# A change to a kernel

A Trainium2 kernel in raw Bass. Each change is traced through the code before it is run; then its result is given, and at the end why.

## The inputs

From the reference program:

~~~python
D_MODEL = 2048
BATCH = 1
SEQ = 512
DEPTH = 1
N_Q_HEADS = 32
N_KV_HEADS = 4
HEAD_DIM = 64
Q_PER_KV = N_Q_HEADS // N_KV_HEADS
WINDOW = 128
BLOCK = 128
ATTN_WIDTH = N_Q_HEADS * HEAD_DIM
KV_WIDTH = N_KV_HEADS * HEAD_DIM
CONV_WIDTH = D_MODEL
CONV_K = 3
N_BRANCHES = 2
Q_OFF = 0
K_OFF = Q_OFF + ATTN_WIDTH
V_OFF = K_OFF + KV_WIDTH
CB_OFF = V_OFF + KV_WIDTH
CC_OFF = CB_OFF + CONV_WIDTH
CH_OFF = CC_OFF + CONV_WIDTH
G_OFF = CH_OFF + CONV_WIDTH
IN_WIDTH = G_OFF + N_BRANCHES * D_MODEL
PEER_HEADS = 8
PEER_N_KEYS = 128
PEER_N_EXPERTS = PEER_N_KEYS * PEER_N_KEYS
PEER_TOPK = 16
PEER_QDIM = 256
PEER_HALF = PEER_QDIM // 2
PEER_CHUNK = 128
LN_EPS = 1e-5
ALPHA = (2.0 * DEPTH) ** 0.25
BETA = (8.0 * DEPTH) ** -0.25
kernel_name = "hybrid_swa_sink_shortconv_peer_deepnorm"
_drawn_inputs = setup_inputs
def setup_inputs(seed: int = 0) -> dict:
    key = jax.random.key(seed)
    ks = jax.random.split(key, 17)
    f32 = jnp.float32
    nrm = lambda k, shape, scale: jax.random.normal(k, shape, f32) * scale
    x = jax.random.normal(ks[0], (BATCH, SEQ, D_MODEL), f32)
    w_in = nrm(ks[1], (DEPTH, D_MODEL, IN_WIDTH), D_MODEL ** -0.5)
    b_gate = nrm(ks[2], (DEPTH, N_BRANCHES * D_MODEL), 0.02)
    sinks = nrm(ks[3], (DEPTH, N_Q_HEADS), 0.5)
    conv_w = nrm(ks[4], (DEPTH, CONV_K, CONV_WIDTH), CONV_K ** -0.5)
    w_attn_out = nrm(ks[5], (DEPTH, ATTN_WIDTH, D_MODEL), ATTN_WIDTH ** -0.5)
    w_conv_out = nrm(ks[6], (DEPTH, CONV_WIDTH, D_MODEL), CONV_WIDTH ** -0.5)
    w_o = nrm(ks[7], (DEPTH, D_MODEL, D_MODEL), BETA * D_MODEL ** -0.5)
    ln1_g = 1.0 + nrm(ks[8], (DEPTH, D_MODEL), 0.02)
    ln1_b = nrm(ks[9], (DEPTH, D_MODEL), 0.02)
    peer_w_q = nrm(ks[10], (DEPTH, D_MODEL, PEER_HEADS * PEER_QDIM), D_MODEL ** -0.5)
    peer_sub_keys = nrm(ks[11], (DEPTH, PEER_HEADS, 2, PEER_N_KEYS, PEER_HALF), PEER_HALF ** -0.5)
    peer_u = nrm(ks[12], (DEPTH, PEER_N_EXPERTS, D_MODEL), D_MODEL ** -0.5)
    peer_v = nrm(ks[13], (DEPTH, PEER_N_EXPERTS, D_MODEL), BETA)
    ln2_g = 1.0 + nrm(ks[14], (DEPTH, D_MODEL), 0.02)
    ln2_b = nrm(ks[15], (DEPTH, D_MODEL), 0.02)
    return {"x": x, "w_in": w_in, "b_gate": b_gate, "sinks": sinks, "conv_w": conv_w,
            "w_attn_out": w_attn_out, "w_conv_out": w_conv_out, "w_o": w_o,
            "ln1_g": ln1_g, "ln1_b": ln1_b, "peer_w_q": peer_w_q, "peer_sub_keys": peer_sub_keys,
            "peer_u": peer_u, "peer_v": peer_v, "ln2_g": ln2_g, "ln2_b": ln2_b}
def setup_inputs(seed=0):
    import zlib
    import numpy as np
    out = dict(_drawn_inputs(seed))
    spreads = {}
    factors = {'b_gate': 4.781, 'sinks': 8.0, 'ln2_g': 2.788, 'ln2_b': 2.75}
    for name, (base, spread) in spreads.items():
        noise = np.random.default_rng([zlib.crc32(name.encode()), seed]).standard_normal(out[name].shape)
        drawn = base * np.exp(spread * noise) if base else spread * noise
        out[name] = __import__('jax').numpy.asarray(drawn.astype(out[name].dtype))
    for name, factor in factors.items():
        out[name] = (out[name] * factor).astype(out[name].dtype)
    return out
~~~

## The kernel

This version passes the check below. Parts that the changes do not touch are left out, as marked.

~~~python
import concourse.bass as bass
from concourse import mybir
from contextlib import ExitStack
F32 = mybir.dt.float32
F32R = mybir.dt.float32r
U32 = mybir.dt.uint32
ALU = mybir.AluOpType
ACT = mybir.ActivationFunctionType
AX = mybir.AxisListType
P = 128
D = 2048
SEQ = 512
HALF = 256
TILES = HALF // P
HALVES = SEQ // HALF
KT = D // P
HD = 64
HEADS = 32
KV_HEADS = 4
EPS = 1e-5
ALPHA = 2.0 ** 0.25
NEG = -1e30
LOWEST = -3.4e38
UC = 256
K_OFF = HEADS * HD
V_OFF = K_OFF + KV_HEADS * HD
CB_OFF = V_OFF + KV_HEADS * HD
CC_OFF = CB_OFF + D
CH_OFF = CC_OFF + D
G_OFF = CH_OFF + D
ORDER = (0, 2, 1, 3)
U_K = 0
U_V = 2
U_Q = 3
U_GA = 11
U_CONV = 27
U_GC = 51
U_OUT = 67
U_PQ = 75
UNITS = 83
PH = 8
NK = 128
TOPK = 16
SLOTS = PH * TOPK
ROWS = 2 * SLOTS
RING = 4
OVERLAP = True
START = 32
def build(nc, x, w_in, b_gate, sinks, conv_w, w_attn_out, w_conv_out, w_o, ln1_g, ln1_b,
          peer_w_q, peer_sub_keys, peer_u, peer_v, ln2_g, ln2_b, out):
    ctx = ExitStack()
    with ctx:
        def sb(name, shape, dt=F32):
            return ctx.enter_context(nc.sbuf_tensor(name, shape, dt))
        def over(tensor_at, name, shape):
            return nc.alloc_sbuf_tensor_at(name, shape, F32R, offset=tensor_at)
        def at(name, shape):
            t = sb(name, shape)
            return t, nc.sbuf_base - 4 * shape[1] * (shape[2] if len(shape) > 2 else 1)
        def sem(name):
            return ctx.enter_context(nc.semaphore(name))
# ... lines 62 to 65 left out
        mT = sb("mT", [P, KT, HALF])
# ... lines 67 to 69 left out
        ln2, ln2_at = at("ln2", [P, 2, D])
# ... lines 71 to 90 left out
        bst = sb("bst", [P, TILES, 4, 6])
        mv = sb("mv", [P, TILES, 2])
        sd = sb("sd", [P, TILES])
        rstd = sb("rstd", [P, TILES])
        bst2 = sb("bst2", [P, 4, 6])
        mv2 = sb("mv2", [P, 2])
        sd2 = sb("sd2", [P, 1])
        rstd2 = sb("rstd2", [P, 1])
# ... lines 99 to 107 left out
        act_hi = over(xT_at, "act_hi", [P, KT, HALF])
        act_lo = over(ln2_at, "act_lo", [P, KT, HALF])
        br_hi = over(aT_at, "br_hi", [P, KT, HALF])
        br_lo = over(cT_at, "br_lo", [P, KT, HALF])
        w_hi = [over(row_at[c], f"w_hi{c}", [P, KT, P]) for c in range(2)]
        w_lo = [over(row_at[2 + c], f"w_lo{c}", [P, KT, P]) for c in range(2)]
        def by_k(n):
            return n == U_V or U_OUT <= n < U_PQ
        def unit_half(n, c):
            if by_k(n):
                return wbuf[n % 2][:, c * KT // 2:(c + 1) * KT // 2, :]
            return wbuf[n % 2][:, :, c * P:(c + 1) * P]
        def part_of(n, w):
            return w[:, :, :].rearrange("p (k a) q -> p k (a q)", a=2) if by_k(n) else w[:, :, :]
        mflat = mT[:, :, :].rearrange("p k t -> p (k t)")
        def scratch(at, n):
            return mflat[:, at:at + n]
# ... lines 125 to 145 left out
        ln1 = aT[:, :, :].rearrange("p k t -> p (k t)").rearrange("p (a d) -> p a d", a=2)
        h1 = cT[:, :, :].rearrange("p k t -> p (k t)").rearrange("p (t d) -> p t d", t=TILES)
        hs = [h0[:, :, :], h1]
        dense_ps = [ctx.enter_context(nc.psum_tensor(f"dense_ps{i}", [P, 2, HALF], F32)) for i in range(4)]
        score_ps = [ctx.enter_context(nc.psum_tensor(f"score_ps{i}", [P, 2, 2 * P], F32)) for i in range(2)]
        oT_ps = ctx.enter_context(nc.psum_tensor("oT_ps", [P, 2 * P], F32))
        o_ps = ctx.enter_context(nc.psum_tensor("o_ps", [P, 4, HD], F32))
        w_ready = [sem(f"w_ready{i}") for i in range(2)]
        k_ready = [sem(f"k_ready{u}") for u in range(2)]
        w_hi_ready = sem("w_hi_ready")
        w_lo_ready = sem("w_lo_ready")
        half_used = sem("half_used")
        tr_lo = sem("tr_lo")
        m_hi = sem("m_hi")
        m_lo = sem("m_lo")
        br_split = sem("br_split")
        ln2_in = sem("ln2_in")
# ... lines 163 to 192 left out
        gate_step = sem("gate_step")
        out_step = sem("out_step")
        stats_step = sem("stats_step")
        sd_ready = sem("sd_ready")
        ln_step = sem("ln_step")
        h_ready = sem("h_ready")
# ... lines 199 to 204 left out
        expert_ready = sem("expert_ready")
# ... lines 206 to 211 left out
        fin_step = sem("fin_step")
        sd2_ready = sem("sd2_ready")
        out_sent = sem("out_sent")
        went_on = sem("went_on")
        CONV_STEPS = (9, 7)
# ... lines 217 to 234 left out
            def load(n, slot, src, col, b):
                if b:
                    sp.wait_ge(dense_ready, n - 1)
                else:
                    sp.wait_ge(w_lo_ready, n * 2 - 2)
                sp.sem_inc(went_on, 1)
                sp.dma_start(wbuf[slot][:, :, :], src[:, :, bass.ds(col, UC)]).then_inc(w_ready[slot], 16)
# ... lines 242 to 286 left out
        def _(pool):
# ... lines 288 to 294 left out
            pool.affine_select(out=mask[:, :, :], in_=mask[:, :, :], compare_op=ALU.is_gt, fill=NEG,
                               base=0, pattern=[[0, 2], [1, 2 * P]], channel_multiplier=-1).then_inc(masks_ok, 1)
            pool.wait_ge(masks_ok, 5)
            pool.affine_select(out=mask[:, :, :], in_=mask[:, :, :], compare_op=ALU.is_ge, fill=NEG,
                               base=P, pattern=[[0, 2], [-1, 2 * P]], channel_multiplier=1).then_inc(masks_ok, 1)
            pool.wait_ge(masks_ok, 6)
            pool.memset(mask[:, 0, 0:P], NEG).then_inc(masks_ok, 1)
            for t in range(HALVES * TILES):
                b = t // TILES
                if t % TILES == 0:
                    pool.wait_ge(expert_ready, 2 * (b + 1))
                for part, tab in ((0, u_tab), (1, v_tab)):
                    row0 = t * ROWS + part * SLOTS
                    with pool.Fori(0, 4) as i:
                        for c in range(2):
                            pool.wait_ge(row_used, 32 * i + (row0 - 16 + 16 * c + START))
                            nc.gpsimd.tensor_copy(cols[:, c, :], expert[:, b, t % TILES, bass.ds(i * 32 + 16 * c, 16)]
                                                  ).then_inc(cols_ready, 1)
# ... lines 313 to 322 left out
        def _(act):
            def move_setup():
                act.wait_ge(setup_ready, 1)
                act.activation(vecs[:, :], oT_ps[:, 0:80], ACT.Copy).then_inc(setup_done, 1)
                for q in range(4):
                    act.wait_ge(setup_ready, 2 + q)
                    act.activation(skT[:, 4 * q:4 * q + 4, :].rearrange("p g n -> p (g n)"),
                                   dense_ps[q][:, :, :].rearrange("p c t -> p (c t)"), ACT.Copy).then_inc(setup_done, 1)
            def move_transposes(call):
                for r in range(8):
                    act.wait_ge(tr_ready, 8 * call + r + 1)
                    act.activation((xT if call > 1 else act_hi)[:, 2 * r:2 * r + 2, :].rearrange("p k t -> p (k t)"),
                                   score_ps[r % 2][:, :, :].rearrange("p k t -> p (k t)"), ACT.Copy).then_inc(tr_done, 1)
            def split_hi(n, c, per=0, i=0):
                if n >= UNITS:
                    return
                if n < 2:
                    act.wait_ge(k_ready[n], 64)
                elif c == 0:
                    act.wait_ge(w_ready[n % 2], (8 * per) * i + 16 * (n // 2))
                if n and c == 0:
                    act.wait_ge(half_used, per * i + n)
                if n and c == 1:
                    act.wait_ge(dense_ready, per * i + n)
                act.activation(part_of(n, w_hi[c]), unit_half(n, c), ACT.Copy).then_inc(w_hi_ready, 1)
            def peer_tile(t, stage_of):
                if "u" in stage_of:
                    act.wait_ge(row_used, ROWS * t + SLOTS + START)
                    act.activation(gelu[:, :], dots[:, :], ACT.Gelu).then_inc(gelu_ready, 1)
                    if t:
                        act.wait_ge(out_sent, 16 * t)
                    act.activation(y[:, :], hs[t // TILES][:, t % TILES, :], ACT.Copy, scale=ALPHA).then_inc(y_init, 1)
                if "v" in stage_of:
                    act.wait_ge(fin_step, 9 * t + 5)
                    act.activation(sd2[:, :], mv2[:, 1:2], ACT.Sqrt, bias=eps[:, :]).then_inc(sd2_ready, 1)
                    act.wait_ge(fin_step, 9 * (t + 1))
                    act.dma_start(out_v[:, t, :], y[:, :]).then_inc(out_sent, 16)
            move_setup()
            for b in range(HALVES):
# ... lines 362 to 398 left out
                with act.Fori(0, 2) as i:
                    for u in range(4):
# ... lines 401 to 407 left out
                        for t in range(TILES):
# ... lines 409 to 422 left out
                            act.activation((br_hi if first else aT)[:, bass.ds(8 * i + 2 * u, 2), t * P:(t + 1) * P],
                                           oT_ps[:, :].rearrange("p (c t) -> p c t", c=2), ACT.Copy).then_inc(aT_done, 1)
                if with_rows:
                    peer_tile(0, "u")
                def gate_units(base, group, bias, i, ahead=True):
                    for c in range(4):
                        n = n0 + base + c
                        act.wait_ge(dense_ready, 4 * i + (n + 1))
                        act.wait_ge(gate_step, group(c // 2, i))
                        if c % 2 == 0:
                            for ct in range(2):
                                last = act.activation(stage[n % 4][:, ct, :], dense_ps[n % 4][:, ct, :], ACT.Sigmoid,
                                                      bias=vecs[:, bass.ds(4 * i + (bias + c + ct), 1)])
                            last.then_inc(dense_out, 1)
                        else:
                            act.activation(stage[n % 4][:, :, :], dense_ps[n % 4][:, :, :], ACT.Copy
                                           ).then_inc(dense_out, 1)
                        if first:
                            split_hi(n + 1, 1, 4, i)
                            if c < 3 or ahead:
                                split_hi(n + 2, 0, 4, i)
                with act.Fori(0, 4) as i:
                    gate_units(U_GA, lambda g, i: 2 * i + (24 * b + g - 1 + START), 0, i)
                act.wait_ge(gate_step, 24 * b + 8 + START)
                with act.Fori(0, 2) as i:
                    for c in range(12):
# ... lines 449 to 462 left out
                if with_rows:
                    peer_tile(1, "u")
                act.wait_ge(gate_step, 24 * (b + 1) + START)
                if first:
                    for r in range(8):
                        act.activation(act_hi[:, 2 * r:2 * r + 2, :], mT[:, 2 * r:2 * r + 2, :], ACT.Copy).then_inc(m_hi, 1)
                    split_hi(U_OUT + 1, 0)
                for part in range(2):
                    for c in range(4):
# ... lines 472 to 514 left out
        def _(pe):
# ... lines 516 to 523 left out
            def transposes(call, src):
                for r in range(8):
                    if 8 * call + r >= 2:
                        if call < 2 or (call == 2 and r < 2):
                            pe.wait_ge(tr_lo, 8 * call + r - 1)
                        else:
                            pe.wait_ge(tr_done, 8 * call + r - 1)
                    for k in range(2):
                        for t in range(TILES):
                            last = nc.tensor.transpose(score_ps[r % 2][:, k, t * P:(t + 1) * P],
                                                       src[:, t, (2 * r + k) * P:(2 * r + k + 1) * P], ident[:, :])
                    last.then_inc(tr_ready, 1)
            def mm_T(n, src, c, k0=0, k1=KT):
                for k in range(k0, k1):
                    last = nc.tensor.matmul(dense_ps[n % 4][:, c, :], wbuf[n % 2][:, k, c * P:(c + 1) * P],
                                            src[:, k, :], start=(k == 0), stop=(k == KT - 1))
                return last
            def begin(n, per, i):
                if n >= UNITS:
                    pe.wait_ge(w_ready[n % 2], (8 * per) * i + 16 * (n // 2 - 1))
                if n >= 4:
                    pe.wait_ge(dense_out, per * i + (n - 3))
            def passes(out, w, x, k, opens=True, closes=True):
                first, last = opens and k == 0, closes and k == KT - 1
                nc.tensor.matmul(out, w[0](k), x[0](k), start=first, stop=False)
                nc.tensor.matmul(out, w[0](k), x[1](k), start=False, stop=False)
                return nc.tensor.matmul(out, w[1](k), x[0](k), start=False, stop=last)
# ... lines 551 to 566 left out
            def unit_T(n, src, per=0, i=0):
                begin(n, per, i)
                half_T(n, src, 0, per, i)
                half_T(n, src, 1, per, i)
            def unit_tokens(n, src, per=0, i=0):
                begin(n, per, i)
                if n < UNITS:
                    for c in range(2):
                        pe.wait_ge(w_lo_ready, (2 * per) * i + (2 * n + c + 1))
                        for t in range(TILES):
                            tok = slice(t * P, (t + 1) * P)
                            for k in range(c * KT // 2, (c + 1) * KT // 2):
                                last = passes(dense_ps[n % 4][:, t, :],
                                              [lambda k: src[0][:, k, tok], lambda k: src[1][:, k, tok]],
                                              [lambda k: part_of(n, w_hi[c])[:, k - c * KT // 2, :],
                                               lambda k: part_of(n, w_lo[c])[:, k - c * KT // 2, :]], k,
                                              opens=t == 0, closes=t == TILES - 1)
                        last.then_inc(dense_ready if c else half_used, 1)
                    return
                for t in range(TILES):
                    for k in range(KT):
                        last = nc.tensor.matmul(dense_ps[n % 4][:, t, :], src[:, k, t * P:(t + 1) * P],
                                                wbuf[n % 2][:, k, :], start=(k == 0), stop=(k == KT - 1))
                last.then_inc(dense_ready, 1)
            for b in range(HALVES):
# ... lines 592 to 677 left out
                if not b:
                    pe.wait_ge(m_lo, 8)
                with pe.Fori(0, 2) as i:
                    for c in range(4):
                        unit_tokens(n0 + U_OUT + c, acts if not b else mT, 4, i)
                pe.wait_ge(h_ready, TILES * (b + 1))
                transposes(2 * b + 1, hs[b])
                pe.wait_ge(tr_done, 16 * b + 16)
                if not b:
# ... lines 687 to 700 left out
        def _(dve):
            V = nc.vector
            class Rows:
                def __init__(self, on, t, part, per, i, base=0):
                    self.on, self.t, self.part, self.per, self.i, self.at = on, t, part, per, i, base
                def use(self, count):
                    if not self.on:
                        return
                    t, per, i = self.t, self.per, self.i
                    for _ in range(count):
                        slot = self.at % RING
                        g = t * ROWS + self.part * SLOTS + self.at
                        dve.wait_ge(row_in[slot], (16 * per // RING) * i + 16 * (g // RING + 1))
                        col = per * i + self.at
                        if self.part == 0:
                            V.scalar_tensor_tensor(out=row[slot][:, :], in0=row[slot][:, :], scalar=1.0,
                                                   in1=hs[t // TILES][:, t % TILES, :], op0=ALU.mult, op1=ALU.mult,
                                                   accum_out=dots[:, bass.ds(col, 1)]).then_inc(row_used, 1)
                        else:
                            dve.wait_ge(row_used, per * i + (g + START))
                            V.scalar_tensor_tensor(out=y[:, :], in0=row[slot][:, :], scalar=wgt[:, bass.ds(col, 1)],
                                                   in1=y[:, :], op0=ALU.mult, op1=ALU.add).then_inc(row_used, 1)
                        self.at += 1
            def weigh(t):
                dve.wait_ge(gelu_ready, t + 1)
                V.tensor_tensor(wgt[:, :], gelu[:, :], gate[:, t // TILES, t % TILES, :], ALU.mult).then_inc(wgt_ready, 1)
                dve.wait_ge(wgt_ready, t + 1)
                dve.wait_ge(y_init, t + 1)
            def finish_tile(t):
                f = 9 * t
                dve.wait_ge(row_used, ROWS * (t + 1) + START)
                for c in range(4):
                    V.bn_stats(bst2[:, c, :], y[:, c * 512:(c + 1) * 512]).then_inc(fin_step, 1)
                dve.wait_ge(fin_step, f + 4)
                V.bn_aggr(mv2[:, :], bst2[:, :, :].rearrange("p c s -> p (c s)")).then_inc(fin_step, 1)
                dve.wait_ge(sd2_ready, t + 1)
                V.reciprocal(rstd2[:, :], sd2[:, :]).then_inc(fin_step, 1)
                dve.wait_ge(fin_step, f + 6)
                V.tensor_scalar(y[:, :], y[:, :], mv2[:, 0:1], rstd2[:, :], ALU.subtract, ALU.mult).then_inc(fin_step, 1)
                dve.wait_ge(fin_step, f + 7)
                dve.wait_ge(ln2_in, 32)
                V.tensor_tensor(y[:, :], y[:, :], ln2[:, 0, :], ALU.mult).then_inc(fin_step, 1)
                dve.wait_ge(fin_step, f + 8)
                V.tensor_tensor(y[:, :], y[:, :], ln2[:, 1, :], ALU.add).then_inc(fin_step, 1)
            for count in (masked, exp_done, pT_copied, attn_ready, aT_done, oT_ready, conv_step, gate_step, out_step,
                          pick_step, ks_out, row_used, br_split):
                dve.sem_inc(count, START)
# ... lines 748 to 757 left out
            def split_lo(q, per=0, i=0):
                n, c = q // 2, q % 2
                if n >= UNITS:
                    return
                dve.wait_ge(w_hi_ready, (2 * per) * i + (q + 1))
                V.tensor_tensor(part_of(n, w_lo[c]), unit_half(n, c), part_of(n, w_hi[c]).bitcast(F32), ALU.subtract
                                ).then_inc(w_lo_ready, 1)
            def split_transposes(call):
                for r in range(8):
                    blk = slice(2 * r, 2 * r + 2)
                    dve.wait_ge(tr_done, 8 * call + r + 1)
                    V.tensor_tensor(act_lo[:, blk, :], score_ps[r % 2][:, :, :],
                                    act_hi[:, blk, :].bitcast(F32), ALU.subtract).then_inc(tr_lo, 1)
            for b in range(HALVES):
# ... lines 772 to 774 left out
                    split_transposes(0)
                    for q in range(9):
                        split_lo(q)
                with dve.Fori(0, 2) as i:
                    rows = Rows(rows_on, 0, 0, 64, i)
                    for u in range(4):
                        for t in range(TILES):
                            s = 16 * b + 2 * u + t
                            for at, h in enumerate(ORDER):
# ... lines 784 to 787 left out
                                                       in1=mask[:, 1 if b or t else 0, :], scale=-(HD ** -0.5),
                                                       scalar=3.0e38, op0=ALU.add, op1=ALU.min,
                                                       accum_out=nmax[:, h:h + 1]).then_inc(masked, 1)
                                rows.use(2)
                            dve.wait_ge(masked, 32 * i + (4 * (s + 1) + START))
                            heads = bass.ds(16 * i + 4 * u, 4)
                            V.tensor_tensor(nmx[:, :], nmax[:, :], nsink[:, heads], ALU.min).then_inc(nmax_ready, 1)
                            dve.wait_ge(nmax_ready, 8 * i + (s + 1))
                            V.tensor_tensor(sarg[:, :], nmx[:, :], sink[:, heads], ALU.add).then_inc(sarg_ready, 1)
                            dve.wait_ge(esink_ready, 8 * i + (s + 1))
                            V.tensor_tensor(den[:, :], rowsum[:, :], esink[:, :], ALU.add).then_inc(den_ready, 1)
                            dve.wait_ge(den_ready, 8 * i + (s + 1))
                            V.reciprocal(rden[:, :], den[:, :]).then_inc(rden_ready, 1)
                            if first:
                                split_lo(2 * (UNITS * b + U_Q + u + 1) + t + 1, 4, i)
                            dve.wait_ge(rden_ready, 8 * i + (s + 1))
                            dve.wait_ge(o_ready, 8 * i + (s + 1))
                            dve.wait_ge(oT_ready, 8 * i + (s + START))
                            V.tensor_tensor(attn.rearrange("p (h d) -> p h d", h=4),
                                            o_ps[:, :, :],
                                            rden[:, :].unsqueeze(2).to_broadcast([P, 4, HD]), ALU.mult
                                            ).then_inc(attn_ready, 1)
                            if first:
                                to = (slice(None), bass.ds(8 * i + 2 * u, 2), slice(t * P, (t + 1) * P))
                                dve.wait_ge(aT_done, 8 * i + (s + 1 + START))
                                V.tensor_tensor(br_lo[to], oT_ps[:, :].rearrange("p (c t) -> p c t", c=2),
                                                br_hi[to].bitcast(F32), ALU.subtract).then_inc(br_split, 1)
                if rows_on:
                    weigh(0)
# ... lines 817 to 832 left out
                with dve.Fori(0, 2) as i:
                    rows = Rows(rows_on, 0, 1, 40, i, base=48)
                    for c in range(4):
# ... lines 836 to 839 left out
                        def step(k):
                            dve.wait_ge(conv_step, (4 * cs) * i + (f + k + START))
# ... lines 842 to 876 left out
                        else:
                            V.tensor_tensor(cT[:, ch, :], sC[:, :, :], sB[:, :, :], ALU.mult).then_inc(conv_step, 1)
                        rows.use(6)
                if rows_on:
                    finish_tile(0)
                def conv_gates(i, part=0):
                    rows = Rows(rows_on, 1, 0, 32, i)
                    for g in range(2):
                        n = UNITS * b + U_GC + 12 * part + 2 * g
                        if first:
                            split_lo(2 * n + 3, 4, i)
                            split_lo(2 * n + 4, 4, i)
                        rows.use(8)
                        dve.wait_ge(dense_out, 4 * i + (n + 2))
                        V.tensor_tensor(stage[n % 4][:, :, :], stage[n % 4][:, :, :],
                                        stage[(n + 1) % 4][:, :, :], ALU.mult).then_inc(gate_step, 1)
                        dve.wait_ge(gate_step, 4 * i + (24 * b + 8 + 12 * part + 2 * g + 1 + START))
                        to = mT[:, bass.ds(4 * i + (12 * part + 2 * g), 2), :]
                        V.tensor_tensor(to, to, stage[n % 4][:, :, :], ALU.add).then_inc(gate_step, 1)
                        rows.use(8)
                        if first:
                            split_lo(2 * n + 5, 4, i)
                            if not (part and g):
                                split_lo(2 * n + 6, 4, i)
                if first:
                    with dve.Fori(0, 3) as i:
                        conv_gates(i)
                    conv_gates(0, 1)
                    for r in range(8):
                        blk = slice(2 * r, 2 * r + 2)
                        dve.wait_ge(m_hi, r + 1)
                        V.tensor_tensor(act_lo[:, blk, :], mT[:, blk, :], act_hi[:, blk, :].bitcast(F32), ALU.subtract
                                        ).then_inc(m_lo, 1)
                    split_lo(2 * (U_OUT + 1))
                else:
                    with dve.Fori(0, 4) as i:
# ... lines 913 to 915 left out
                if b:
                    dve.wait_ge(xres_in, 16)
                def add_out(i, part=0):
                    rows = Rows(rows_on, 1, 1, 32, i)
                    for c in range(4):
                        n = UNITS * b + U_OUT + 4 * part + c
                        to = hs[b][:, :, bass.ds(i * (4 * UC) + (4 * part + c) * UC, UC)]
                        dve.wait_ge(dense_out, 4 * i + (n + 1))
                        V.scalar_tensor_tensor(out=to, in0=to, scalar=ALPHA, in1=stage[n % 4][:, :, :],
                                               op0=ALU.mult, op1=ALU.add).then_inc(out_step, 1)
                        rows.use(8)
                        if first:
                            split_lo(2 * n + 3)
                            if 4 * part + c < 7:
                                split_lo(2 * n + 4)
# ... lines 931 to 933 left out
                else:
                    with dve.Fori(0, 2) as i:
                        add_out(i)
                dve.wait_ge(out_step, 8 * (b + 1) + START)
                for t in range(TILES):
                    for c in range(4):
                        V.bn_stats(bst[:, t, c, :], hs[b][:, t, c * 512:(c + 1) * 512]).then_inc(stats_step, 1)
                for t in range(TILES):
                    dve.wait_ge(stats_step, 10 * b + 8)
                    V.bn_aggr(mv[:, t, :], bst[:, t, :, :].rearrange("p c s -> p (c s)")).then_inc(stats_step, 1)
                dve.wait_ge(sd_ready, b + 1)
                V.reciprocal(rstd[:, :], sd[:, :]).then_inc(ln_step, 1)
                dve.wait_ge(ln_step, 5 * b + 1)
                dve.wait_ge(ln1_in, 32 * (b + 1))
                for t in range(TILES):
                    V.tensor_scalar(hs[b][:, t, :], hs[b][:, t, :], mv[:, t, 0:1], rstd[:, t:t + 1],
                                    ALU.subtract, ALU.mult).then_inc(ln_step, 1)
                for t in range(TILES):
                    dve.wait_ge(ln_step, 5 * b + 2 + t)
                    V.tensor_tensor(hs[b][:, t, :], hs[b][:, t, :], ln1[:, 0, :], ALU.mult).then_inc(ln_step, 1)
                for t in range(TILES):
                    dve.wait_ge(ln_step, 5 * b + 4 + t)
                    V.tensor_tensor(hs[b][:, t, :], hs[b][:, t, :], ln1[:, 1, :], ALU.add).then_inc(h_ready, 1)
                if first:
                    split_transposes(1)
                    split_lo(2 * (U_PQ + 1))
                def pick(i, part=0):
                    rows = Rows(rows_on, 1, 1, 32, i, base=SLOTS // 2)
                    for c in range(4):
                        n = UNITS * b + U_PQ + 4 * part + c
                        f = 12 * (8 * b + 4 * part + c)
                        sc = ks[:, c % 2, :, :, :]
                        both = [(t, a) for t in range(TILES) for a in range(2)]
                        def step(k):
                            dve.wait_ge(pick_step, 48 * i + (f + k + START))
                            dve.sem_inc(went_on, 1)
                        rows.use(8)
                        if first:
                            split_lo(2 * n + 3)
                        dve.wait_ge(ks_out, 4 * i + (8 * b + 4 * part + c + 1 + START))
                        dve.sem_inc(went_on, 1)
                        for t, a in both:
# ... lines 976 to 993 left out
                                                   tops[:, t, 0, :].unsqueeze(2).to_broadcast([P, TOPK, TOPK]),
                                                   tops[:, t, 1, :].unsqueeze(1).to_broadcast([P, TOPK, TOPK]), ALU.add)
                        last.then_inc(pick_step, 1)
                        if first:
                            split_lo(2 * n + 4)
                        step(5)
                        for t in range(TILES):
                            last = V.max(bests[:, t, 0:8], cand[:, t, :])
# ... lines 1002 to 1033 left out
                V.tensor_tensor(gate[:, b, :, :].rearrange("p t (h k) -> p (t h) k", h=PH),
                                best[:, :, :, :].rearrange("p t h k -> p (t h) k"),
                                best[:, :, :, 0:1].rearrange("p t h k -> p (t h) k").to_broadcast([P, TILES * PH, TOPK]),
                                ALU.subtract).then_inc(gather_step, 1)
                k = 1
                for t in range(TILES):
                    for a, key in ((0, key0), (1, key1)):
                        pos = found[:, t, :, a * TOPK:(a + 1) * TOPK].unsqueeze(3).to_broadcast([P, PH, TOPK, TOPK])
                        num = found[:, t, :, (2 + a) * TOPK:(3 + a) * TOPK].unsqueeze(2).to_broadcast([P, PH, TOPK, TOPK])
# ... lines 1043 to 1051 left out
                        V.tensor_reduce(key.rearrange("p (h k) -> p h k", h=PH), onehot, AX.X, ALU.add
                                        ).then_inc(gather_step, 1)
                        k += 1
                    dve.wait_ge(gather_step, f + k)
                    V.scalar_tensor_tensor(out=expert[:, b, t, :], in0=key0, scalar=float(NK), in1=key1,
                                           op0=ALU.mult, op1=ALU.add).then_inc(expert_ready, 1)
                dve.wait_ge(gexp_ready, b + 1)
                gv = gate[:, b, :, :].rearrange("p t (h k) -> p (t h) k", h=PH)
                V.tensor_reduce(gsum[:, :, :].rearrange("p t h -> p (t h)"), gv, AX.X, ALU.add).then_inc(gather_step, 1)
                dve.wait_ge(gather_step, f + 14)
                V.reciprocal(grec[:, :, :], gsum[:, :, :]).then_inc(gate_norm, 1)
# ... lines 1063 to 1076 left out
_OUTS = [((1, SEQ, D), 'float32')]
_INS = ["x", "w_in", "b_gate", "sinks", "conv_w", "w_attn_out", "w_conv_out", "w_o", "ln1_g", "ln1_b",
        "peer_w_q", "peer_sub_keys", "peer_u", "peer_v", "ln2_g", "ln2_b"]
def kernel(**inputs):
# ... lines 1081 to 1086 left out
    for name in _INS:
        a = _np.ascontiguousarray(inputs[name])
        arrays[f"in_{name}_dram"] = a
        args.append(nc.dram_tensor(f"in_{name}_dram", a.shape, _mybir.dt.from_np(a.dtype), kind="ExternalInput").ap())
    for i, (shape, dtype) in enumerate(_OUTS):
        dt = _mybir.dt.from_np(_np.dtype(dtype))
        args.append(nc.dram_tensor(f"out_{i}_dram", shape, dt, kind="ExternalOutput").ap())
# ... lines 1094 to 1097 left out
~~~

## The check

Each version is built for the chip and then run in the instruction-level simulator with its race detector on. The run must end, and the outputs must be finite and agree with the reference within bounds. A version can fail by a data race, a semaphore race, a deadlock, NaN or inf, wrong values, a read of memory that it has not written, or a refusal by the build. The simulator fills memory that was never written with NaN and refuses most reads of bytes that still belong to an earlier tile.

## Change 1, to the kernel above

~~~diff
--- before.py
+++ after.py
@@ -299,10 +299,15 @@
                                base=P, pattern=[[0, 2], [-1, 2 * P]], channel_multiplier=1).then_inc(masks_ok, 1)
             pool.wait_ge(masks_ok, 6)
             pool.memset(mask[:, 0, 0:P], NEG).then_inc(masks_ok, 1)
+            for q in range(2 * U_PQ + 3, 2 * UNITS):
+                n, c = q // 2, q % 2
+                pool.wait_ge(w_hi_ready, q + 1)
+                pool.wait_ge(w_lo_ready, q)
+                nc.gpsimd.tensor_tensor(w_lo[c][:, :, :], unit_half(n, c), w_hi[c][:, :, :].bitcast(F32), ALU.subtract
+                                        ).then_inc(w_lo_ready, 1)
             for t in range(HALVES * TILES):
                 b = t // TILES
-                if t % TILES == 0:
-                    pool.wait_ge(expert_ready, 2 * (b + 1))
+                pool.wait_ge(expert_ready, t + 1)
                 for part, tab in ((0, u_tab), (1, v_tab)):
                     row0 = t * ROWS + part * SLOTS
                     with pool.Fori(0, 4) as i:
@@ -353,9 +358,9 @@
                         act.wait_ge(out_sent, 16 * t)
                     act.activation(y[:, :], hs[t // TILES][:, t % TILES, :], ACT.Copy, scale=ALPHA).then_inc(y_init, 1)
                 if "v" in stage_of:
-                    act.wait_ge(fin_step, 9 * t + 5)
+                    act.wait_ge(fin_step, 8 * t + 5)
                     act.activation(sd2[:, :], mv2[:, 1:2], ACT.Sqrt, bias=eps[:, :]).then_inc(sd2_ready, 1)
-                    act.wait_ge(fin_step, 9 * (t + 1))
+                    act.wait_ge(fin_step, 8 * (t + 1))
                     act.dma_start(out_v[:, t, :], y[:, :]).then_inc(out_sent, 16)
             move_setup()
             for b in range(HALVES):
@@ -424,6 +429,8 @@
                                            oT_ps[:, :].rearrange("p (c t) -> p c t", c=2), ACT.Copy).then_inc(aT_done, 1)
                 if with_rows:
                     peer_tile(0, "u")
+                def split_m_hi(r):
+                    act.activation(act_hi[:, 2 * r:2 * r + 2, :], mT[:, 2 * r:2 * r + 2, :], ACT.Copy).then_inc(m_hi, 1)
                 def gate_units(base, group, bias, i, ahead=True):
                     for c in range(4):
                         n = n0 + base + c
@@ -439,6 +446,10 @@
                                            ).then_inc(dense_out, 1)
                         if first:
                             split_hi(n + 1, 1, 4, i)
+                            if c == 2 and not ahead:
+                                act.wait_ge(gate_step, 24 * b + 22 + START)
+                                for r in range(7):
+                                    split_m_hi(r)
                             if c < 3 or ahead:
                                 split_hi(n + 2, 0, 4, i)
                 with act.Fori(0, 4) as i:
@@ -464,8 +475,7 @@
                     peer_tile(1, "u")
                 act.wait_ge(gate_step, 24 * (b + 1) + START)
                 if first:
-                    for r in range(8):
-                        act.activation(act_hi[:, 2 * r:2 * r + 2, :], mT[:, 2 * r:2 * r + 2, :], ACT.Copy).then_inc(m_hi, 1)
+                    split_m_hi(7)
                     split_hi(U_OUT + 1, 0)
                 for part in range(2):
                     for c in range(4):
@@ -528,6 +538,8 @@
                             pe.wait_ge(tr_lo, 8 * call + r - 1)
                         else:
                             pe.wait_ge(tr_done, 8 * call + r - 1)
+                    if call % 2 and r % 4 == 0:
+                        pe.wait_ge(h_ready, TILES * (call + r // 4))
                     for k in range(2):
                         for t in range(TILES):
                             last = nc.tensor.transpose(score_ps[r % 2][:, k, t * P:(t + 1) * P],
@@ -680,7 +692,6 @@
                 with pe.Fori(0, 2) as i:
                     for c in range(4):
                         unit_tokens(n0 + U_OUT + c, acts if not b else mT, 4, i)
-                pe.wait_ge(h_ready, TILES * (b + 1))
                 transposes(2 * b + 1, hs[b])
                 pe.wait_ge(tr_done, 16 * b + 16)
                 if not b:
@@ -727,7 +738,7 @@
                 dve.wait_ge(wgt_ready, t + 1)
                 dve.wait_ge(y_init, t + 1)
             def finish_tile(t):
-                f = 9 * t
+                f = 8 * t
                 dve.wait_ge(row_used, ROWS * (t + 1) + START)
                 for c in range(4):
                     V.bn_stats(bst2[:, c, :], y[:, c * 512:(c + 1) * 512]).then_inc(fin_step, 1)
@@ -736,12 +747,12 @@
                 dve.wait_ge(sd2_ready, t + 1)
                 V.reciprocal(rstd2[:, :], sd2[:, :]).then_inc(fin_step, 1)
                 dve.wait_ge(fin_step, f + 6)
-                V.tensor_scalar(y[:, :], y[:, :], mv2[:, 0:1], rstd2[:, :], ALU.subtract, ALU.mult).then_inc(fin_step, 1)
+                dve.wait_ge(ln2_in, 32)
+                V.scalar_tensor_tensor(out=y[:, :], in0=y[:, :], scalar=mv2[:, 0:1], in1=ln2[:, 0, :],
+                                       op0=ALU.subtract, op1=ALU.mult).then_inc(fin_step, 1)
                 dve.wait_ge(fin_step, f + 7)
-                dve.wait_ge(ln2_in, 32)
-                V.tensor_tensor(y[:, :], y[:, :], ln2[:, 0, :], ALU.mult).then_inc(fin_step, 1)
-                dve.wait_ge(fin_step, f + 8)
-                V.tensor_tensor(y[:, :], y[:, :], ln2[:, 1, :], ALU.add).then_inc(fin_step, 1)
+                V.scalar_tensor_tensor(out=y[:, :], in0=y[:, :], scalar=rstd2[:, :], in1=ln2[:, 1, :],
+                                       op0=ALU.mult, op1=ALU.add).then_inc(fin_step, 1)
             for count in (masked, exp_done, pT_copied, attn_ready, aT_done, oT_ready, conv_step, gate_step, out_step,
                           pick_step, ks_out, row_used, br_split):
                 dve.sem_inc(count, START)
@@ -775,8 +786,10 @@
                     split_transposes(0)
                     for q in range(9):
                         split_lo(q)
+                else:
+                    Rows(rows_on, 0, 0, 0, 0).use(16)
                 with dve.Fori(0, 2) as i:
-                    rows = Rows(rows_on, 0, 0, 64, i)
+                    rows = Rows(rows_on, 0, 0, 56, i, base=16)
                     for u in range(4):
                         for t in range(TILES):
                             s = 16 * b + 2 * u + t
@@ -788,7 +801,7 @@
                                                        in1=mask[:, 1 if b or t else 0, :], scale=-(HD ** -0.5),
                                                        scalar=3.0e38, op0=ALU.add, op1=ALU.min,
                                                        accum_out=nmax[:, h:h + 1]).then_inc(masked, 1)
-                                rows.use(2)
+                                rows.use(1)
                             dve.wait_ge(masked, 32 * i + (4 * (s + 1) + START))
                             heads = bass.ds(16 * i + 4 * u, 4)
                             V.tensor_tensor(nmx[:, :], nmax[:, :], nsink[:, heads], ALU.min).then_inc(nmax_ready, 1)
@@ -800,6 +813,7 @@
                             V.reciprocal(rden[:, :], den[:, :]).then_inc(rden_ready, 1)
                             if first:
                                 split_lo(2 * (UNITS * b + U_Q + u + 1) + t + 1, 4, i)
+                            rows.use(2)
                             dve.wait_ge(rden_ready, 8 * i + (s + 1))
                             dve.wait_ge(o_ready, 8 * i + (s + 1))
                             dve.wait_ge(oT_ready, 8 * i + (s + START))
@@ -807,6 +821,7 @@
                                             o_ps[:, :, :],
                                             rden[:, :].unsqueeze(2).to_broadcast([P, 4, HD]), ALU.mult
                                             ).then_inc(attn_ready, 1)
+                            rows.use(1)
                             if first:
                                 to = (slice(None), bass.ds(8 * i + 2 * u, 2), slice(t * P, (t + 1) * P))
                                 dve.wait_ge(aT_done, 8 * i + (s + 1 + START))
@@ -879,12 +894,20 @@
                         rows.use(6)
                 if rows_on:
                     finish_tile(0)
+                def split_m_lo(r):
+                    blk = slice(2 * r, 2 * r + 2)
+                    dve.wait_ge(m_hi, r + 1)
+                    V.tensor_tensor(act_lo[:, blk, :], mT[:, blk, :], act_hi[:, blk, :].bitcast(F32), ALU.subtract
+                                    ).then_inc(m_lo, 1)
                 def conv_gates(i, part=0):
                     rows = Rows(rows_on, 1, 0, 32, i)
                     for g in range(2):
                         n = UNITS * b + U_GC + 12 * part + 2 * g
                         if first:
                             split_lo(2 * n + 3, 4, i)
+                            if part and g:
+                                for r in range(7):
+                                    split_m_lo(r)
                             split_lo(2 * n + 4, 4, i)
                         rows.use(8)
                         dve.wait_ge(dense_out, 4 * i + (n + 2))
@@ -902,11 +925,7 @@
                     with dve.Fori(0, 3) as i:
                         conv_gates(i)
                     conv_gates(0, 1)
-                    for r in range(8):
-                        blk = slice(2 * r, 2 * r + 2)
-                        dve.wait_ge(m_hi, r + 1)
-                        V.tensor_tensor(act_lo[:, blk, :], mT[:, blk, :], act_hi[:, blk, :].bitcast(F32), ALU.subtract
-                                        ).then_inc(m_lo, 1)
+                    split_m_lo(7)
                     split_lo(2 * (U_OUT + 1))
                 else:
                     with dve.Fori(0, 4) as i:
@@ -916,14 +935,22 @@
                 if b:
                     dve.wait_ge(xres_in, 16)
                 def add_out(i, part=0):
-                    rows = Rows(rows_on, 1, 1, 32, i)
+                    rows = Rows(rows_on, 1, 1, 28, i)
                     for c in range(4):
                         n = UNITS * b + U_OUT + 4 * part + c
                         to = hs[b][:, :, bass.ds(i * (4 * UC) + (4 * part + c) * UC, UC)]
                         dve.wait_ge(dense_out, 4 * i + (n + 1))
                         V.scalar_tensor_tensor(out=to, in0=to, scalar=ALPHA, in1=stage[n % 4][:, :, :],
                                                op0=ALU.mult, op1=ALU.add).then_inc(out_step, 1)
-                        rows.use(8)
+                        rows.use(7)
+                        if c % 2:
+                            dve.wait_ge(out_step, 4 * i + (8 * b + 4 * part + c + 1 + START))
+                            dve.sem_inc(went_on, 1)
+                            for t in range(TILES):
+                                V.bn_stats(bst[:, t, bass.ds(2 * i + (2 * part + c // 2), 1), :]
+                                           .rearrange("p o s -> p (o s)"),
+                                           hs[b][:, t, bass.ds(i * (4 * UC) + (4 * part + c - 1) * UC, 2 * UC)]
+                                           ).then_inc(stats_step, 1)
                         if first:
                             split_lo(2 * n + 3)
                             if 4 * part + c < 7:
@@ -934,31 +961,33 @@
                 else:
                     with dve.Fori(0, 2) as i:
                         add_out(i)
-                dve.wait_ge(out_step, 8 * (b + 1) + START)
-                for t in range(TILES):
-                    for c in range(4):
-                        V.bn_stats(bst[:, t, c, :], hs[b][:, t, c * 512:(c + 1) * 512]).then_inc(stats_step, 1)
+                ln_rows = Rows(rows_on, 1, 1, 0, 0, base=56)
                 for t in range(TILES):
                     dve.wait_ge(stats_step, 10 * b + 8)
                     V.bn_aggr(mv[:, t, :], bst[:, t, :, :].rearrange("p c s -> p (c s)")).then_inc(stats_step, 1)
+                ln_rows.use(1)
                 dve.wait_ge(sd_ready, b + 1)
                 V.reciprocal(rstd[:, :], sd[:, :]).then_inc(ln_step, 1)
                 dve.wait_ge(ln_step, 5 * b + 1)
                 dve.wait_ge(ln1_in, 32 * (b + 1))
-                for t in range(TILES):
-                    V.tensor_scalar(hs[b][:, t, :], hs[b][:, t, :], mv[:, t, 0:1], rstd[:, t:t + 1],
-                                    ALU.subtract, ALU.mult).then_inc(ln_step, 1)
-                for t in range(TILES):
-                    dve.wait_ge(ln_step, 5 * b + 2 + t)
-                    V.tensor_tensor(hs[b][:, t, :], hs[b][:, t, :], ln1[:, 0, :], ALU.mult).then_inc(ln_step, 1)
-                for t in range(TILES):
-                    dve.wait_ge(ln_step, 5 * b + 4 + t)
-                    V.tensor_tensor(hs[b][:, t, :], hs[b][:, t, :], ln1[:, 1, :], ALU.add).then_inc(h_ready, 1)
+                for c in range(2):
+                    part_c = slice(c * (D // 2), (c + 1) * (D // 2))
+                    for t in range(TILES):
+                        V.scalar_tensor_tensor(out=hs[b][:, t, part_c], in0=hs[b][:, t, part_c], scalar=mv[:, t, 0:1],
+                                               in1=ln1[:, 0, part_c], op0=ALU.subtract, op1=ALU.mult
+                                               ).then_inc(ln_step, 1)
+                    ln_rows.use(1)
+                    for t in range(TILES):
+                        dve.wait_ge(ln_step, 5 * b + 2 + 2 * c + t)
+                        V.scalar_tensor_tensor(out=hs[b][:, t, part_c], in0=hs[b][:, t, part_c], scalar=rstd[:, t:t + 1],
+                                               in1=ln1[:, 1, part_c], op0=ALU.mult, op1=ALU.add).then_inc(h_ready, 1)
+                    ln_rows.use(1)
+                ln_rows.use(3)
                 if first:
                     split_transposes(1)
                     split_lo(2 * (U_PQ + 1))
                 def pick(i, part=0):
-                    rows = Rows(rows_on, 1, 1, 32, i, base=SLOTS // 2)
+                    rows = Rows(rows_on, 1, 1, 24, i, base=SLOTS // 2)
                     for c in range(4):
                         n = UNITS * b + U_PQ + 4 * part + c
                         f = 12 * (8 * b + 4 * part + c)
@@ -967,9 +996,7 @@
                         def step(k):
                             dve.wait_ge(pick_step, 48 * i + (f + k + START))
                             dve.sem_inc(went_on, 1)
-                        rows.use(8)
-                        if first:
-                            split_lo(2 * n + 3)
+                        rows.use(3)
                         dve.wait_ge(ks_out, 4 * i + (8 * b + 4 * part + c + 1 + START))
                         dve.sem_inc(went_on, 1)
                         for t, a in both:
@@ -994,8 +1021,7 @@
                                                    tops[:, t, 0, :].unsqueeze(2).to_broadcast([P, TOPK, TOPK]),
                                                    tops[:, t, 1, :].unsqueeze(1).to_broadcast([P, TOPK, TOPK]), ALU.add)
                         last.then_inc(pick_step, 1)
-                        if first:
-                            split_lo(2 * n + 4)
+                        rows.use(3)
                         step(5)
                         for t in range(TILES):
                             last = V.max(bests[:, t, 0:8], cand[:, t, :])
@@ -1036,6 +1062,7 @@
                                 best[:, :, :, 0:1].rearrange("p t h k -> p (t h) k").to_broadcast([P, TILES * PH, TOPK]),
                                 ALU.subtract).then_inc(gather_step, 1)
                 k = 1
+                rows = Rows(rows_on, 1, 1, 0, 0, base=SLOTS - 16)
                 for t in range(TILES):
                     for a, key in ((0, key0), (1, key1)):
                         pos = found[:, t, :, a * TOPK:(a + 1) * TOPK].unsqueeze(3).to_broadcast([P, PH, TOPK, TOPK])
@@ -1052,6 +1079,7 @@
                         V.tensor_reduce(key.rearrange("p (h k) -> p h k", h=PH), onehot, AX.X, ALU.add
                                         ).then_inc(gather_step, 1)
                         k += 1
+                        rows.use(4)
                     dve.wait_ge(gather_step, f + k)
                     V.scalar_tensor_tensor(out=expert[:, b, t, :], in0=key0, scalar=float(NK), in1=key1,
                                            op0=ALU.mult, op1=ALU.add).then_inc(expert_ready, 1)
~~~

### Trace

1. Hunks in order.
 - Pool: new loop q=153..165 writing `w_lo[c]`, incrementing `w_lo_ready`; per-tile `expert_ready` wait.
 - Act `peer_tile`: `fin_step` 9 becomes 8 per tile.
 - Act `gate_units`: `split_m_hi(0..6)` moves in at c==2; block 7 stays.
 - PE: the `h_ready` wait moves into `transposes`.
 - DVE `finish_tile`: two fused ops on `y`.
 - DVE attention: 16 rows ahead, 7 per step.
 - DVE `conv_gates`: `split_m_lo` moves in.
 - DVE `add_out`: 7 rows, `bn_stats` inside.
 - DVE LN1: fused column halves.
 - DVE `pick`: no `split_lo`, 3+3 rows; 16 rows in the gather.

2. Does Pool's range match the removed splits? Old `pick` called `split_lo(2 * n + 3)` and `split_lo(2 * n + 4)` for n=75..82: q=153,154,...; q>=166 returned. The new range is 153..165, the same set. DVE's last is `split_lo(2 * (U_PQ + 1))`, q=152, giving `w_lo_ready`=153. Pool's first trip waits for `w_lo_ready` >= 153 and `w_hi_ready` >= 154, so two engines share the semaphore but every DVE increment precedes the first Pool one. Later trips wait on Pool's own predecessor. No value can be reached by either engine's increment in turn.

3. May Pool overwrite `w_lo[c]`? For q=154 (unit 77, c=0), Act's `split_hi` waits `half_used` >= 77, so PE has finished unit 76's first half; for c=1 it waits `dense_ready` >= n. Pool waits on the resulting `w_hi_ready`, which also stands behind `w_ready` for `wbuf`. `by_k` is false for units 76..82, so `w_lo[c][:, :, :]` matches `unit_half`'s shape. Operands are SBUF only, so the Trainium skill's PSUM page ban on GpSimd is not met. SP's reload waits `w_lo_ready`, now Pool's completion for these units; with b set it waits `dense_ready`, which follows PE's use of that split.

4. Can `expert_ready` >= 1 release row DMAs too early? `row` shares storage with `w_hi`/`w_lo`. The first expert increment follows all eight `pick` units, each behind `ks_out`, hence behind PE's units and Pool's splits. Pool copies `expert[:, 0, 0, ...]` while DVE writes `expert[:, 0, 1, ...]`: different bytes. Placement of `onehot` and the keys is left out; the shown `scratch` helper cuts from `mT`, not from `row`.

5. Row counts. Tile 0 u: 16 + 2 × 56, and 8 steps × (4 + 2 + 1) = 56, total 128. At i=1, base 16: col starts at 72, wait grows by 16*56//4 = 224, that is 14 loads of each slot. Tile 1 v: `add_out` 2 × 28 = 56; LN 1 + 2 + 2 + 3 = 8, to 64; `pick` 2 × 4 × 6 = 48, to 112; gather 4 × 4 = 16, to 128. The strides 28 and 24 divide by RING. The v chain's `row_used` wait still rises by one per row.

6. Does `finish_tile(1)` precede the gather's rows? It would then wait for `row_used` 512+32 with 16 rows unissued. Its call is in left-out lines, either before or after the gather; this cannot be settled from the print. The new rows sit before line 1063, so a call there would be in order.

7. `finish_tile`: 4 + 1 + 1 + 1 + 1 = 8 increments. Act waits 8t+5 (aggregate) and 8(t+1) (final add); for t=1 these are 13 and 16. The f+6 wait covers `mv2` and `rstd2`; f+7 covers the first fused write. (y−mean)·g·rstd+b equals the old result apart from rounding order.

8. Early m split: `act_hi` holds the x operand; is PE finished with it? In the last group n=63..66, even c is Sigmoid, the gate, and odd c a Copy, the branch output. At c==2 Act has waited for `dense_ready` 66, so gate unit 65 is done; unit 66 is a branch output. Which operand it takes is in left-out PE lines; the separate `br_hi`/`br_lo` storage indicates it does not touch `act_hi`. `gate_step` 22: 8 + 12 + 2 after part 1, g=0, whose `to` is k 12..13, block 6. So blocks 0..6 are final; block 7 waits for 24.

9. Can that order lock? DVE reaches 22 after splits 129 and 130 and `dense_out` 65. Act gave these at earlier c. DVE then takes 131, 132, 133; Act issues `split_hi(66, 1)` (q=133) before `split_m_hi`. DVE does `split_m_lo(0..6)`, then q=134, in Act's own order (`split_hi(67, 0)` follows the m splits). Unit 66 needs only 132 and 133, so Act's c=3 gets its `dense_ready`. q=135 comes from Act at c=3. Block 7 ends `m_hi` and `m_lo` at 8, and PE awaits `m_lo` at 8. No cycle remains.

10. `add_out` statistics: c=1 waits `out_step` 4i+8b+4part+2+START, covering both 256-column writes, then reads 512 columns at (c−1)·256. Indices 2i+2part+c//2 run 0,1,2,3 in either form. Eight `stats_step` increments plus two aggregates keep the 10b spacing. The removed bulk `out_step` wait is replaced by these and the `stats_step` wait.

11. LN1: `ln_step` is 1 + 2 + 2 = 5 per half; the waits 5b+2+2c+t give 2,3 then 4,5 for b=0, each covering its own tile. `h_ready` is now 4 per half: call 1 waits 2 at r=0 and 4 at r=4; call 3 waits 6 and 8. Rounds 0..3 read columns up to 8·128 = 1024, exactly the first half. PE and DVE then touch disjoint columns. `score_ps` reuse is still behind `tr_lo` or `tr_done`.

12. Same-engine hazards: the Trainium skill's VectorE page says the pipeline drain does not make a read-after-write safe. The new fused pairs each have a semaphore wait between write and read, and `bn_stats` has its `out_step` wait.

13. Weighing: every printed count closes. The riskiest new access is the early `split_m_hi` overwrite of `act_hi`, closed by `act.wait_ge(dense_ready, 4 * i + (n + 1))` at c=2; the next is Pool's `w_lo`, closed by its two waits. The residue is the unseen place of `finish_tile(1)`. A pass is forecast.

Verdict before the run: it passes the check (chance of passing: 81 in 100).

### Result

The version passed the check.

## Why change 1 passed

A near version deadlocked:

~~~text
DeadlockException: Deadlock detected!
simulate(): machine quiescent with 44 timeline(s) still parked — deadlock:
  core 0 I-11953: parked on SemWait { wait: SyncWait { sync_type: semaphore, id: 149, ant_name: Some("ks_out"), wait_mode: sem_ge_imm, wait_value: Some(34), wait_reg: None }, receive_overhead_ns: 11 }
  core 0 I-335: parked on SemWait { wait: SyncWait { sync_type: semaphore, id: 105, ant_name: Some("w_lo_ready"), wait_mode: sem_ge_reg, wait_value: None, wait_reg: Some("SP_tmp_332") }, receive_overhead_ns: 0 }
[cut]
~~~

From that version to this one:

~~~diff
--- before.py
+++ after.py
@@ -986,4 +986,5 @@
                 if first:
                     split_transposes(1)
+                    split_lo(2 * (U_PQ + 1))
                 def pick(i, part=0):
                     rows = Rows(rows_on, 1, 1, 24, i, base=SLOTS // 2)
~~~

The easiest place to break is the handover of the low-half splits from DVE to Pool. Pool's loop starts at `2 * U_PQ + 3` = 153 and waits `pool.wait_ge(w_lo_ready, q)`, so it needs 153 increments from DVE, for q=0 to 152. The last `add_out` split is q=151: n=74 gives `split_lo(2 * n + 3)`, and `split_lo(2 * n + 4)` is skipped at the eighth unit. Only `split_lo(2 * (U_PQ + 1))` supplies q=152.

The near version lacks that line. The count stops at 152, Pool cannot take its first trip, and no split follows. Unit 76 is left without its low halves, so PE stops before it. The message shows the end of that chain: a wait for `ks_out` at 34, which is `START` + 2, the second `pick` unit, unit 76. The `w_lo_ready` wait on register `SP_tmp_332` is likely SP's weight load; the part of the message that is printed neither gives its value nor names the Pool instruction.

The rule comes from the code: the k-th increment of this one counter stands for split k-1, so no split may be missing between two producers. In the passing version Pool's wait for 153 also orders every DVE increment before Pool's first.

The trace in hindsight. Step 2 decided it: it recounted the removed `pick` splits as 153 to 165, took DVE's last as "q=152, giving `w_lo_ready`=153", and matched that to Pool's first wait. That is the very line whose absence deadlocked the near version. Step 13 ranked the early `act_hi` overwrite above the Pool handover, though both were closed. The trace named three places as resting on left-out lines: the place of `onehot` and the keys in step 4, the place of `finish_tile(1)` in step 6, and the operand of unit 66 in step 8. The pass settles these for the simulator's check only; nothing here was run on a chip.

To carry over. When the later part of a numbered sequence moves to another engine on the same counter, check that the first engine still produces every item up to the new engine's first wait, including an item issued outside the loops.
